# A change to a kernel

A Trainium2 kernel in raw Bass. Each change is traced through the code before it is run; then its result is given, and at the end why.

## The inputs

From the reference program:

~~~python
D_MODEL = 1024
BATCH = 1
SEQ = 512
DEPTH = 2
DEC_BATCH = 8
DEC_SEQ = 1
PAST_LEN = 4096
PAGE_SIZE = 128
F32 = jnp.float32
EPS = 1e-6
N_EVEN = (DEPTH + 1) // 2
N_ODD = DEPTH // 2
H_RET = 4
DK_RET = D_MODEL // 8
DV_RET = 2 * DK_RET
RET_CHUNK = 128
H_DIFF = 4
DH_DIFF = D_MODEL // 16
DV_DIFF = 2 * DH_DIFF
Q_BLOCK = 128
ROPE_THETA = 10000.0
RET_QK = H_RET * DK_RET
RET_V = H_RET * DV_RET
DIFF_QK = H_DIFF * 2 * DH_DIFF
DIFF_V = H_DIFF * DV_DIFF
EVEN_IN = 2 * RET_QK + 2 * RET_V + 2 * DIFF_QK + DIFF_V
EVEN_MIX = RET_V + DIFF_V
EVEN_SPLITS = (RET_QK, 2 * RET_QK, 2 * RET_QK + RET_V, 2 * RET_QK + 2 * RET_V,
               2 * RET_QK + 2 * RET_V + DIFF_QK, 2 * RET_QK + 2 * RET_V + 2 * DIFF_QK)
GMLP_E = 3 * D_MODEL
GMLP_GROUPS = 8
GMLP_CHUNK = 128
D_FF = 4 * D_MODEL
kernel_name = "hybrid_retention_diffattn_gmlp_decode_step"
~~~

The reference program's inputs, by name, type and shape:

~~~text
x_prompt: float32 [1, 512, 1024]
x_sample: float32 [8, 1, 1024]
state_ret: float32 [1, 8, 4, 128, 256]
cache_k: float32 [1, 320, 128, 4, 128]
cache_v: float32 [1, 320, 128, 4, 128]
page_table: int32 [8, 32]
rms_mix_g: float32 [2, 1024]
rms_ffn_g: float32 [2, 1024]
w_ffn_up: float32 [2, 1024, 4096]
w_ffn_down: float32 [2, 4096, 1024]
w_in_even: float32 [1, 1024, 4608]
w_out_even: float32 [1, 1536, 1024]
q_norm_g: float32 [1, 64]
k_norm_g: float32 [1, 64]
lam_q1: float32 [1, 64]
lam_k1: float32 [1, 64]
lam_q2: float32 [1, 64]
lam_k2: float32 [1, 64]
subln_g: float32 [1, 128]
w_in_odd: float32 [1, 1024, 6144]
ln_v_g: float32 [1, 3072]
ln_v_b: float32 [1, 3072]
w_s: float32 [1, 8, 128, 128]
b_s: float32 [1, 8, 128]
w_out_odd: float32 [1, 3072, 1024]
~~~

## The kernel

This version passes the check below. Parts that the changes do not touch are left out, as marked.

~~~python
import math
from contextlib import ExitStack
import concourse.bass as bass
import numpy as np
from concourse import mybir
DT = mybir.dt
F32, F32R, I32 = DT.float32, DT.float32r, DT.int32
ACT = mybir.ActivationFunctionType
ALU = mybir.AluOpType
AXX = mybir.AxisListType.X
P = 128
D = 1024
SEQ = 512
NS = 8
T = SEQ + NS
HALF = T // 2
KD = D // P
NT = SEQ // P
D_FF, E_G = 4096, 3072
PAST, PAGE = 4096, 128
NPAGES = PAST // PAGE
EPS = 1e-6
H = 4
DKR, DVR = 128, 256
DH = 64
# ... lines 26 to 28 left out
KC, CW = 4, 256
AHEAD = 3
N_IN, N_V = 18, 12
IN_COLS = ([3072 + CW * i for i in range(6)] + [CW * i for i in range(4)]
           + [c + CW * h for h in range(H) for c in (1024, 2048)])
PHASES = {}
def _phases():
    at = 0
# ... lines 37 to 40 left out
        PHASES[name] = (at, groups, macros)
# ... lines 42 to 46 left out
MID = ["up00", "up01", "u0", "u1", "up10", "up11"]
MID0 = {n: 2 * sum(PHASES[m][2] for m in MID[:i]) for i, n in enumerate(MID)}
GP = 2
# ... lines 50 to 56 stand in the diff
def kv_step(j):
    out = []
    if j < NG:
# ... lines 60 to 67 stand in the diff
        out.append(("soft3", j // GPS - 1))
    v = j - LAG
    if v >= 0:
# ... lines 71 to 76 stand in the diff
    for m in ROPED:
# ... lines 78 to 85 stand in the diff
        if 2 <= i < len(UNITS) + 2:
            after[at].append(("dB", i - 2))
        if 1 <= i < len(UNITS) + 1:
# ... lines 89 to 93 left out
    for h in range(H):
        line = [(11 + 2 * h, t) for t in range(NT + 1)] + [(12 + 2 * h, 0)]
        for i, at in enumerate(line):
            if i >= 2:
                after[at].append(("rC", h, i - 2))
            if 1 <= i < NT + 1:
                after[at].append(("rB", h, i - 1))
# ... lines 101 to 111 stand in the diff
    return after
AFTER = plan()
ORDER = [s for m in range(N_IN + 1) for t in range(NT + 1) for s in AFTER[m, t]]
TURN_FILL = {s: i for i, s in enumerate([s for s in ORDER if s[0] in ("turn", "dB")])}
OUT_FILL = {s: i for i, s in enumerate([s for s in ORDER if s[0] in ("qb", "snew", "dB", "rB", "pvT")])}
def constants():
    f = np.float32
    i = np.arange(P)
    ident = np.eye(P, dtype=f)
    causal = np.greater_equal(i[None, :], i[:, None]).astype(f)
# ... lines 122 to 128 stand in the diff
    g = np.array(GAMMA, np.float64)
    xi = np.ones((P, NT + 1, H))
# ... lines 131 to 141 stand in the diff
def wait(eng, sem, value):
    if isinstance(value, int) and value <= 0:
        return
    eng.wait_ge(sem, value)
# ... lines 146 to 163 left out
class Chain:
    def __init__(self, eng, sem):
        self.eng, self.sem, self.n = eng, sem, 0
    def __call__(self, ins):
        self.n += 1
        ins.then_inc(self.sem, 1)
        self.eng.wait_ge(self.sem, self.n)
class Chunk:
    def __init__(self, first, per, i, off):
        self.n = first + off + per * i
        self.slot = (first + off) % 4
        self.landed = 16 * ((first + off) // 2 + 1) + 8 * per * i
# ... lines 176 to 182 stand in the diff
            def __init__(self, start, end=None):
                self.at, self.end = (start + 31) & ~31, end or LIMIT
            def __call__(self, name, shape, dt=F32):
                tile = nc.alloc_sbuf_tensor_at(name, shape, dt, offset=self.at)
                self.at = (self.at + 4 * int(np.prod(shape[1:])) + 31) & ~31
                assert self.at <= self.end + 31, (name, self.at - self.end)
                return tile
        r = Region(nc.sbuf_base)
# ... lines 191 to 197 stand in the diff
        xg_hi = r("xg_hi", [P, KD, T], F32R)
        xg_lo = r("xg_lo", [P, KD, T], F32R)
        ones = r("ones", [P, P])
# ... lines 201 to 208 left out
        rstdB = r("rstdB", [P, T])
        sq = r("sq", [P, 2, T])
        sqsum = r("sqsum", [P, T])
# ... lines 212 to 224 stand in the diff
        rkn = r("rkn", [P, NT, 512])
        pq = r("pq", [P, 2, 512])
        aT = r("aT", [P, 512])
        over1 = r.at
        qT = r("qT", [P, H, SEQ])
        kT = r("kT", [P, H, SEQ])
        dvn = r("dvn", [P, NT, 512])
        over2 = r.at
# ... lines 233 to 244 stand in the diff
        vst = r("vst", [81, P])
        r = Region(over1, over2)
        ro = r("ro", [P, NT, 1024])
# ... lines 248 to 263 left out
        OTs, pn, zp, vTs, snw = (tiny[:, 64 * i:64 * i + 64] for i in range(5))
        rr = tiny[:, 320:340]
        mxm, nmx, zz, rz, rsd, mv = (tiny[:, 340 + 2 * i:342 + 2 * i] for i in range(6))
        dn4, so4, so4r = tiny[:, 352:356], tiny[0:NS, 356:360], tiny[0:NS, 360:364]
# ... lines 268 to 274 stand in the diff
        tmp2 = r("tmp2", [P, 2, T])
        bst5 = r("bst5", [P, 5, N_V, 6])
        sTs = r("sTs", [P, 24, NS])
# ... lines 278 to 291 left out
        wsr = r("wsr", [P, 8, P])
# ... lines 293 to 298 left out
        ps = ctx.enter_context(nc.psum_tensor("ps", [P, 8, 512], F32))
        NAT, PV, PAIR, TURN, OUT = (0, 1), (2, 3), (4, 5), 6, 7
# ... lines 301 to 304 left out
        def sem(name):
            return ctx.enter_context(nc.semaphore(name))
        const_loaded, x_loaded, vec_loaded, row_loaded, pt_loaded = (
            sem(n) for n in ("const_loaded", "x_loaded", "vec_loaded", "row_loaded", "pt_loaded"))
        raw_loaded = [sem(f"raw_loaded{i}") for i in range(2)]
        hi_made, lo_made, chunk_multiplied = sem("hi_made"), sem("lo_made"), sem("chunk_multiplied")
        xg_hi_made, xg_lo_made = sem("xg_hi_made"), sem("xg_lo_made")
        nat_ready, nat_read, acc_read = sem("nat_ready"), sem("nat_read"), sem("acc_read")
        sq_made, sq_summed = sem("sq_made"), sem("sq_summed")
        stat_ready, root_made, rstd_made = sem("stat_ready"), sem("root_made"), sem("rstd_made")
        mid_made, mid_hi_made, mid_lo_made, gelu_made = (
            sem(n) for n in ("mid_made", "mid_hi_made", "mid_lo_made", "gelu_made"))
        pro_turned, pro_copied, pro_root, pro_set = (sem(n) for n in ("pro_turned", "pro_copied", "pro_root", "pro_set"))
        lam_sums, lam_exps, lam_made = sem("lam_sums"), sem("lam_exps"), sem("lam_made")
        act_chain, dve_chain = sem("act_chain"), sem("dve_chain")
        turn_ready, turn_read, out_ready, out_read, pair_ready = (
            sem(n) for n in ("turn_ready", "turn_read", "out_ready", "out_read", "pair_ready"))
# ... lines 322 to 327 stand in the diff
        row_max, all_max, shifted, exped, o_copied, snew_rows = (
            sem(n) for n in ("row_max", "all_max", "shifted", "exped", "o_copied", "snew_rows"))
        d_max, d_exp, d_mixed, d_sq, d_ss, d_root, d_done = (
            sem(n) for n in ("d_max", "d_exp", "d_mixed", "d_sq", "d_ss", "d_root", "d_done"))
        r_masked, r_state, r_stats, r_root, r_done, ret_stored = (
            sem(n) for n in ("r_masked", "r_state", "r_stats", "r_root", "r_done", "ret_stored"))
        s_zeroed, s_turned, s_placed, k_masked, outer_ready, state_made, s_out = (
            sem(n) for n in ("s_zeroed", "s_turned", "s_placed", "k_masked", "outer_ready", "state_made", "s_out"))
        s0_loaded = [sem(f"s0_loaded{i}") for i in range(2)]
        s0_stored = [sem(f"s0_stored{i}") for i in range(2)]
        so_stats, so_root, so_done = sem("so_stats"), sem("so_root"), sem("so_done")
        f_z, f_squared, f_ss, f_root, f_done = (sem(n) for n in ("f_z", "f_squared", "f_ss", "f_root", "f_done"))
        mix_ready, mix_hi, mix_lo = sem("mix_ready"), sem("mix_hi"), sem("mix_lo")
# ... lines 341 to 343 left out
        ein_ready, ein_read, lnrow_used, gate_loaded, lnb_loaded = (
            sem(n) for n in ("ein_ready", "ein_read", "lnrow_used", "gate_loaded", "lnb_loaded"))
        y_turned, y_copied, stored = sem("y_turned"), sem("y_copied"), sem("stored")
        SCALE = float(DH) ** -0.5
# ... lines 348 to 357 left out
        def lo(dve, c):
            if isinstance(c.n, int) and c.n >= CHUNKS:
                return
            dve.wait_ge(hi_made, c.n + 1)
            dve.tensor_tensor(w_lo[:, c.slot], raw[:, c.slot % 2], w_hi[:, c.slot].bitcast(F32),
                              ALU.subtract).then_inc(lo_made, 1)
        def multiplied(name, mac):
            c0, groups, _ = PHASES[name]
# ... lines 366 to 368 left out
        def _(sp):
            sp.dma_start(cst[:, :], consts).then_inc(const_loaded, 16)
            for row, v in ((0, rms_mix_g), (16, rms_ffn_g), (32, ln_v_g), (56, ln_v_b), (80, subln_g)):
                n = int(np.prod(v.shape)) // P
                sp.dma_start(vst[row:row + n, :], v.rearrange("l (k p) -> (l k) p", p=P)).then_inc(vec_loaded, 16)
            sp.dma_start(xss[:, :], xs_dram).then_inc(x_loaded, 16)
            sp.dma_start(xst[:, :, :], x_prompt[0].rearrange("(t p) d -> p t d", p=P)).then_inc(x_loaded, 16)
            def chunk_in(c, w, g, at):
# ... lines 377 to 385 stand in the diff
                    for mm in range(per):
                        for g in range(groups):
                            chunk_in(Chunk(c0, groups * per, i, groups * mm + g), w, g, CW * per * i + CW * mm)
                repeat(sp, macros // per, step, first=1)
            def mlp(layer):
                for h in range(2):
                    stream(f"up{layer}{h}", w_ffn_up[layer][:, 2048 * h:2048 * h + 2048], 2)
                    stream(f"dn{layer}{h}", w_ffn_down[layer][2048 * h:2048 * h + 2048, :], 2)
            stream("oe", w_out_even[0], 4)
            mlp(0)
            stream("v", w_in_odd[0][:, E_G:2 * E_G], 2)
            for h in range(2):
                stream(f"u{h}", w_in_odd[0][:, 1536 * h:1536 * h + 1536], 2)
                stream(f"oo{h}", w_out_odd[0][1536 * h:1536 * h + 1536, :], 4)
            mlp(1)
# ... lines 401 to 408 stand in the diff
                sp.wait_ge(s0_stored[i], 16 * NS // 2)
        @block.gpsimd
        def _(pool):
            pool.memset(ones[:, :], 1.0).then_inc(pro_set, 1)
            pool.dma_start(ptb[:, :], page_table.rearrange("s n -> (s n)").unsqueeze(0)).then_inc(pt_loaded, 16)
            pool.dma_start(sug[:, :], subln_g[0].partition_broadcast(P)).then_inc(row_loaded, 16)
            for i, v in enumerate((q_norm_g, k_norm_g)):
# ... lines 416 to 439 stand in the diff
                if n == 0:
                    wait(pool, stat_ready, e - 1)
                    pool.tensor_copy(sqsum[:, :], sq[:, k % 2, :]).then_inc(sq_summed, 1)
                else:
                    pool.wait_ge(sq_summed, k)
                    pool.tensor_tensor(sqsum[:, :], sqsum[:, :], sq[:, k % 2, :], ALU.add).then_inc(sq_summed, 1)
# ... lines 446 to 465 left out
            def gate(half):
                name = f"u{half}"
                def make(b, n):
                    pool.wait_ge(gelu_made, n + (MID0[name] - MID0["u0"] + 1))
                    wait(pool, mid_lo_made, n + (MID0[name] - 1))
# ... lines 471 to 478 left out
            pool.wait_ge(ret_stored, 16 * H)
            for n in range(KD):
                add_square(1, n)
# ... lines 482 to 488 stand in the diff
                           ).then_inc(gate_loaded, 16)
            pool.dma_start(lnrow[:, :], ln_v_g[0].partition_broadcast(NS)).then_inc(gate_loaded, 16)
            pool.wait_ge(lnrow_used, 1)
# ... lines 492 to 498 left out
        def _(act):
# ... lines 500 to 519 left out
            act.activation(rootN, ssN, ACT.Sqrt, scale=1.0 / D, bias=EPS).then_inc(pro_root, 1)
            act.wait_ge(lam_sums, 1)
            act.activation(lamv[:, 2:4], lamv[:, 0:2], ACT.Exp).then_inc(lam_exps, 1)
            def evacuate(m, t):
# ... lines 524 to 529 left out
                func = ACT.Copy
                if m in ROPED:
                    i = ROPED.index(m)
# ... lines 533 to 539 stand in the diff
                    dst = dvn[:, t, cols] if t < NT else svs[:, cols]
                else:
                    h, gate = (m - 10) // 2, (m - 10) % 2
                    cols = slice(DVR * h, DVR * h + DVR)
                    if gate:
                        func = ACT.Silu
                        if t < NT:
                            wait(act, r_done, NT * (h - 1) + t + 1)
                        dst = sg[:, t, :] if t < NT else srg[:, cols]
                    else:
# ... lines 550 to 559 left out
                        dst = rv[:, 1 - h % 2, t, :] if t < NT else srv[:, cols]
                act.activation(dst, src, func, scale=rstdN[rows, t:t + 1]).then_inc(nat_read, 1)
            def act_step(step):
                kind, i = step[0], step[1] if len(step) > 1 else None
                if kind == "rope" and i < 4:
                    n = ROPED.index(i)
                    act.wait_ge(nat_read, 5 * (i + 1))
                    wait(act, roped, n)
                    act.activation(swp[:, :, :], stg[:, n % 3], ACT.Square).then_inc(rope_squared, 1)
                    act.wait_ge(rope_summed, n + 1)
                    act.activation(rr, rr, ACT.Sqrt, scale=1.0 / DH, bias=EPS).then_inc(rope_rooted, 1)
                elif kind == "turn":
                    hh = step[2]
                    act.wait_ge(turn_ready, TURN_FILL[step] + 1)
                    dst = {0: qT, 2: kT, 6: rqT, 8: rkT}[i & ~1][:, 2 * (i % 2) + hh, :]
                    act.activation(dst, ps[:, TURN, :], ACT.Copy).then_inc(turn_read, 1)
                    if i in (2, 3) and hh == 1:
# ... lines 577 to 583 stand in the diff
                elif kind == "qb":
                    wait(act, k_scored, GPS * (i - 1))
                    act.wait_ge(out_ready, OUT_FILL[step] + 1)
                    act.activation(Qb[:, i % 2, :], ps[:, OUT, :], ACT.Copy).then_inc(out_read, 1)
                elif kind == "snew":
                    act.wait_ge(out_ready, OUT_FILL[step] + 1)
# ... lines 590 to 601 stand in the diff
                    q = UNITS[i][0]
                    nk = P * (q + 1)
                    act.wait_ge(d_max, i + 1)
                    if i:
                        act.wait_ge(turn_ready, TURN_FILL["dB", i - 1] + 1)
                    for m in range(2):
                        e = act.activation(pq[:, m, 0:nk], ps[:, PAIR[m], 0:nk], ACT.Exp, bias=nmx[:, m:m + 1],
                                           scale=SCALE, accum_out=zz[:, m:m + 1])
# ... lines 610 to 724 left out
            c0, _, macros = PHASES["v"]
            def v_step(i):
                for mm in range(2):
# ... lines 728 to 732 left out
                    for t in range(NT + 1):
                        if t < NT:
                            act.wait_ge(nat_ready, NT * mac + (NT * N_IN + t + 1))
# ... lines 736 to 738 left out
                        dst = vn[:, t, span(CW * mac, CW)] if t < NT else vs[:, span(CW * mac, CW)]
                        act.activation(dst, ps[rows, t, 0:CW], ACT.Gelu, scale=rstdN[rows, t:t + 1]).then_inc(nat_read, 1)
# ... lines 741 to 744 left out
            act.wait_ge(R_ready, 1)
            act.activation(RB[:, 0:4, :], ps[:, 7, :].rearrange("p (g t) -> p g t", g=4), ACT.Copy)
# ... lines 747 to 753 stand in the diff
            mlp(1, 3, None)
            for k in range(KD):
# ... lines 756 to 758 left out
            for i in range(2):
                act.wait_ge(y_turned, KD + 1 + i)
                act.activation(yss[:, 512 * i:512 * i + 512], ps[0:NS, 4 + i, :], ACT.Copy).then_inc(y_copied, 1)
        @block.vector
        def _(dve):
# ... lines 764 to 785 left out
            def rope_step(m):
# ... lines 787 to 817 left out
                chain(dve.tensor_tensor(xa[:, :, 1, :], xa[:, :, 1, :], sa[:, :, 1, :], ALU.add))
                if not diff:
                    dec = (C["xi"] if m < 8 else C["kd"]).rearrange("p (t h) -> p t h", h=H)[:, :, 2 * (m % 2):2 * (m % 2) + 2]
# ... lines 821 to 826 stand in the diff
                dve.tensor_copy(row[:, cols], x[0:NS, NT, :]).then_inc(roped, 1)
            def dve_step(step):
                kind, i = step[0], step[1] if len(step) > 1 else None
                if kind == "rope":
# ... lines 831 to 865 stand in the diff
                    for m in range(2):
                        last = dve.tensor_reduce(mxm[:, m:m + 1], ps[:, PAIR[m], 0:nk], AXX, ALU.max)
                    chain(last)
                    wait(dve, d_exp, i)
                    dve.tensor_scalar(nmx, mxm, -SCALE, None, ALU.mult).then_inc(d_max, 1)
# ... lines 871 to 896 left out
                    dve.tensor_tensor(scm[:, :], ps[:, PAIR[0], 0:P], C["causal"], ALU.mult).then_inc(r_masked, 1)
# ... lines 898 to 907 left out
                elif kind == "rB":
                    c = NT * step[1] + step[2]
                    dve.wait_ge(out_ready, OUT_FILL[step] + 1)
                    dve.tensor_copy(onat[:, :], ps[:, OUT, 0:DVR]).then_inc(out_read, 1)
                    dve.wait_ge(out_read, OUT_FILL[step] + 1)
                    chain(dve.bn_stats(bst, onat[:, :]))
                    wait(dve, r_root, c)
                    dve.bn_aggr(mv, bst).then_inc(r_stats, 1)
                elif kind == "rC":
# ... lines 917 to 920 left out
                    out = ro[:, n, DVR * h:DVR * h + DVR]
                    chain(dve.tensor_scalar(out, onat[:, :], mv[:, 0:1], rsd[:, 1:2], ALU.subtract, ALU.mult))
# ... lines 923 to 935 stand in the diff
            def mask_keys(s):
                wait(dve, outer_ready, s - 1)
                dve.tensor_scalar(kmask[:, s % 2, :], srk, ident[0:NS, s:s + 1], None, ALU.mult).then_inc(k_masked, 1)
# ... lines 939 to 1019 left out
            def expand(name, gelu, e=None):
                c0, groups, macros = PHASES[name]
                def step(i):
                    for mm in range(2):
# ... lines 1024 to 1029 left out
                        for b in range(2):
                            n = 4 * i + 2 * mm + b
                            wait(dve, mid_made, n + (MID0[name] - 1))
# ... lines 1033 to 1038 left out
                repeat(dve, macros // 2, step, first=1)
            def mlp(layer, e, following):
                expand(f"up{layer}0", False, e)
# ... lines 1042 to 1047 stand in the diff
            def v_step(i):
                for mm in range(2):
                    splits(c0, 4, i, 2 * mm)
# ... lines 1051 to 1054 left out
                    for t in range(NT + 1):
                        dve.wait_ge(nat_read, 5 * mac + (5 * N_IN + t + 1))
# ... lines 1057 to 1072 left out
            dve.wait_ge(v_root, 1)
            chain(dve.reciprocal(lnr, lnr))
            for t in range(NT):
# ... lines 1076 to 1082 stand in the diff
            dve.wait_ge(R_copied, 1)
            def gate_block(c):
                g = c // 3
# ... lines 1086 to 1089 left out
                dve.scalar_tensor_tensor(blk, ps[:, 1 + c % 4, :].rearrange("p (t c) -> p t c", t=NT),
                                         vecs[:, LG + c:LG + c + 1], tb[:, c % 2, :].unsqueeze(1).broadcast_to([P, NT, P]),
                                         ALU.mult, ALU.add).then_inc(ein_read, 1)
# ... lines 1093 to 1106 left out
        def _(pe):
# ... lines 1108 to 1122 left out
            def natural(m_chunks, t, bank):
                tok = slice(P * t, P * t + (P if t < NT else NS))
                out = ps[0:P if t < NT else NS, bank, 0:CW]
                for g in range(2):
                    for k in range(KC):
                        kk, slot = KC * g + k, m_chunks[g].slot
# ... lines 1129 to 1136 left out
            def pe_step(step):
                kind, i = step[0], step[1] if len(step) > 1 else None
# ... lines 1139 to 1146 left out
                elif kind == "qb":
                    pe.wait_ge(roped, 2)
                    wait(pe, out_read, OUT_FILL[step])
                    pe.matmul(ps[:, OUT, :], ident[0:NS, i:i + 1].broadcast_to([NS, P]), sqs, start=True, stop=True
                              ).then_inc(out_ready, 1)
                elif kind == "snew":
                    pe.wait_ge(snew_rows, 1)
                    wait(pe, out_read, OUT_FILL[step])
                    pe.matmul(ps[:, OUT, 0:64], ones[0:NS, :], sexp, start=True, stop=True).then_inc(out_ready, 1)
# ... lines 1156 to 1174 stand in the diff
                    q, h = UNITS[i]
                    nk = P * (q + 1)
                    if i == 0:
                        pe.wait_ge(turn_read, TURN_FILL["turn", 3, 1] + 1)
                    wait(pe, d_exp, i)
                    for m in range(2):
                        rows, out = slice(DH * m, DH * m + DH), ps[:, PAIR[m], 0:nk]
                        pe.matmul(out, qT[rows, h, P * q:P * q + P], kT[rows, h, 0:nk], start=True, stop=False,
                                  skip_group_check=True)
                        last = pe.matmul(ps[:, PAIR[m], nk - P:nk], ident, C["hide"], start=False, stop=True,
                                         skip_group_check=True)
# ... lines 1186 to 1273 left out
            def wide(name, per, src_hi, src_lo, ready, counts, e=None, first=1):
                c0, groups, macros = PHASES[name]
                def step(i):
                    for mm in range(per):
                        s = mm % 2
                        wait(pe, acc_read, 2 * per * i + (BLOCK0[name] + 2 * mm - 2))
                        for g in range(groups):
# ... lines 1281 to 1283 left out
                            for blk in range(2):
                                for k in range(KC):
                                    for hf in range(2):
                                        tok = slice(HALF * hf, HALF * hf + HALF)
                                        out = ps[:, 4 * s + 2 * blk + hf, 0:HALF]
                                        kk, cols = KC * g + k, slice(P * blk, P * blk + P)
# ... lines 1290 to 1293 left out
                                        mm_ = pe.matmul(out, wl, xh, start=False, stop=kk == KC * groups - 1,
                                                        skip_group_check=True)
# ... lines 1296 to 1301 left out
            def squares(e):
                pe.wait_ge(sq_summed, KD * e)
                pe.wait_ge(acc_read, BLOCK0[{1: "up00", 2: "u0", 3: "up10"}[e]])
                if e == 2:
                    for t in range(NT + 1):
                        rows = P if t < NT else NS
                        pe.matmul(ps[0:rows, 5, t:t + 1], sqsum[:, P * t:P * t + rows], ones[:, 0:1], start=True, stop=True,
                                  skip_group_check=True)
# ... lines 1310 to 1320 left out
            c0, _, macros = PHASES["v"]
            def v_step(i):
                for mm in range(2):
                    mac = 2 * i + mm
                    cs = [Chunk(c0, 4, i, 2 * mm + g) for g in range(2)]
                    pe.wait_ge(lo_made, cs[1].n + 1)
                    for t in range(NT + 1):
                        if isinstance(mac, int) and mac == 0:
                            pe.wait_ge(xg_lo_made, KD * 3)
                            pe.wait_ge(acc_read, BLOCK0["u0"])
                        else:
                            pe.wait_ge(nat_read, 5 * mac + (5 * N_IN - 5 + t + 1))
                        natural(cs, t, t)
                        if isinstance(mac, int) and mac == 0 and t == 1:
# ... lines 1335 to 1341 stand in the diff
            pe.wait_ge(ws_masked, 1)
            pe.wait_ge(nat_read, 5 * (N_IN + N_V))
            for g in range(8):
# ... lines 1345 to 1348 left out
            for c in range(24):
                wait(pe, ein_read, c - 3)
# ... lines 1351 to 1355 left out
            for c in range(24):
                last = pe.matmul(ps[:, 5, NS * c:NS * c + NS], vs[:, P * c:P * c + P], dg[:, c // 3, :], start=True, stop=True,
                                 skip_group_check=True)
# ... lines 1359 to 1377 left out
_INS = ["x_prompt", "x_sample", "state_ret", "cache_k", "cache_v", "page_table", "rms_mix_g", "rms_ffn_g", "w_ffn_up",
        "w_ffn_down", "w_in_even", "w_out_even", "q_norm_g", "k_norm_g", "lam_q1", "lam_k1", "lam_q2", "lam_k2", "subln_g",
        "w_in_odd", "ln_v_g", "ln_v_b", "w_s", "b_s", "w_out_odd"]
# ... lines 1381 to 1387 stand in the diff
        arrays[f"in_{name}"] = a
# ... lines 1389 to 1394 stand in the diff
~~~

## The check

Each version is built for the chip and then run in the instruction-level simulator with its race detector on. The run must end, and the outputs must be finite and agree with the reference within bounds. A version can fail by a data race, a semaphore race, a deadlock, NaN or inf, wrong values, a read of memory that it has not written, or a refusal by the build. The simulator fills memory that was never written with NaN and refuses most reads of bytes that still belong to an earlier tile.

## Change 1, to the kernel above

~~~diff
--- before.py
+++ after.py
@@ -50,7 +50,7 @@
 GPS = NPAGES // GP
 NG = NS * GPS
 LAG = GPS + 2
-KSLOTS, VSLOTS = 2, 2
+KSLOTS, VSLOTS = 3, 3
 STEPS = NG + LAG
 ROPED = (0, 1, 2, 3, 6, 7, 8, 9)
 UNITS = [(q, h) for q in range(NT) for h in range(H)]
@@ -60,8 +60,8 @@
         out.append(("K", j))
         if (j + 1) % GPS == 0:
             out.append(("soft1", j // GPS))
-            if j // GPS + 2 < NS:
-                out.append(("qb", j // GPS + 2))
+        if j >= GPS and j % GPS == 4 and j // GPS + 1 < NS:
+            out.append(("qb", j // GPS + 1))
     if j >= GPS and j % GPS == 0 and j // GPS <= NS:
         out.append(("soft2", j // GPS - 1))
     if j >= GPS and j % GPS == 1 and j // GPS <= NS:
@@ -71,6 +71,8 @@
         out.append(("V", v))
         if (v + 1) % GPS == 0:
             out.append(("pvT", v // GPS))
+    if 0 <= v + 1 < NG:
+        out.append(("split", v + 1))
     return out
 def plan():
     after = {(m, t): [] for m in range(N_IN + 1) for t in range(NT + 1)}
@@ -78,8 +80,8 @@
         after[m + 1, 0].append(("rope", m))
         after[m + 2, 0].append(("turn", m, 0))
         after[m + 2, 1].append(("turn", m, 1))
-    after[3, 1].append(("qb", 0))
-    after[3, 2].append(("qb", 1))
+    after[2, 3].append(("qb", 0))
+    after[2, 4].append(("qb", 1))
     after[4, 1].append(("snew",))
     slots = [(m, t) for m in range(6, 11) for t in range(NT + 1)]
     for i, at in enumerate(slots):
@@ -101,11 +103,12 @@
             if i < NT:
                 after[at].append(("rA", h, i))
     step = 0
-    for m in range(4, N_IN):
+    for m in range(3, N_IN):
         for t in range(NT + 1):
             for _ in range(2):
-                after[m, t] += kv_step(step)
-                step += 1
+                if step < STEPS:
+                    after[m, t] += kv_step(step)
+                    step += 1
     while step < STEPS:
         after[N_IN, NT] += kv_step(step)
         step += 1
@@ -122,7 +125,7 @@
     hide = np.where(i[None, :] > i[:, None], f(-1e30), f(0)).astype(f)
     pos = np.concatenate([np.arange(SEQ), np.full(P, PAST)]).astype(f)
     def tables(d):
-        inv = (f(1.0) / np.power(f(10000.0), np.arange(0, d, 2, dtype=f) / f(d)).astype(f)).astype(f)
+        inv = (f(1.0) / np.power(10000.0, np.arange(0, d, 2) / d).astype(f)).astype(f)
         ang = (pos[:, None] * inv[None, :]).astype(f)
         return tuple(fn(ang).astype(f).reshape(NT + 1, P, d // 2).transpose(1, 0, 2).reshape(P, -1)
                      for fn in (np.cos, np.sin))
@@ -131,11 +134,12 @@
     kd = np.full((P, NT + 1, H), DKR ** -0.5)
     xi[:, :NT] = (g[None, :] ** (i[:, None] + 1.0))[:, None]
     kd[:, :NT] *= (g[None, :] ** -(i[:, None] + 1.0))[:, None]
-    parts = [ident, causal, hide, *tables(DKR), *tables(DH), xi.reshape(P, -1).astype(f), kd.reshape(P, -1).astype(f)]
+    fold = np.equal(i[:, None] % NS, np.arange(NS)[None, :]).astype(f)
+    parts = [ident, causal, hide, fold, *tables(DKR), *tables(DH), xi.reshape(P, -1).astype(f), kd.reshape(P, -1).astype(f)]
     return np.concatenate(parts, axis=1).astype(f)
 CONST_AT = {}
 NCONST = 0
-for _n, _w in (("ident", P), ("causal", P), ("hide", P), ("cosr", 5 * 64), ("sinr", 5 * 64), ("cosd", 5 * 32),
+for _n, _w in (("ident", P), ("causal", P), ("hide", P), ("fold", NS), ("cosr", 5 * 64), ("sinr", 5 * 64), ("cosd", 5 * 32),
                ("sind", 5 * 32), ("xi", 20), ("kd", 20)):
     CONST_AT[_n] = (NCONST, _w)
     NCONST += _w
@@ -176,7 +180,7 @@
 def build(nc, x_prompt, x_sample, state_ret, cache_k, cache_v, page_table, rms_mix_g, rms_ffn_g, w_ffn_up, w_ffn_down,
           w_in_even, w_out_even, q_norm_g, k_norm_g, lam_q1, lam_k1, lam_q2, lam_k2, subln_g, w_in_odd, ln_v_g,
           ln_v_b, w_s, b_s, w_out_odd, consts,
-          y_prompt, y_sample, ret_prompt, ret_sample, k_prompt, v_prompt, k_sample, v_sample, gv_sample):
+          y_prompt, y_sample, ret_prompt, ret_sample, k_prompt, v_prompt, k_sample, v_sample, gv_sample, x_kept):
     with ExitStack() as ctx:
         LIMIT = nc.sbuf_usable_end
         class Region:
@@ -191,7 +195,9 @@
         cst = r("cst", [P, NCONST])
         C = {n: cst[:, a:a + w] for n, (a, w) in CONST_AT.items()}
         ident = C["ident"]
+        x_at = r.at
         xT = r("xT", [P, KD, T])
+        x_end = r.at
         raw = r("raw", [P, 2, KC, CW])
         w_hi = r("w_hi", [P, 4, KC, CW], F32R)
         w_lo = r("w_lo", [P, 4, KC, CW], F32R)
@@ -212,13 +218,15 @@
         base = r.at
         r = Region(shared, base)
         swp = r("swp", [P, 5, CW])
-        osb = r("osb", [NS, 512])
+        osb = r("osb", [2 * NS, 512])
         gqk = r("gqk", [P, 2, DH])
         sug = r("sug", [P, P])
         r = Region(base)
-        kbuf = r("kbuf", [P, KSLOTS, GP, 512])
-        vbuf = r("vbuf", [P, VSLOTS, GP, 512])
-        Sc = r("Sc", [P, 3, NPAGES + 1, 8])
+        vat = r.at + (KSLOTS - 1) * GP * 2048
+        kbuf = [r(f"kbuf{i}", [P, GP, 512]) for i in range(KSLOTS - 1)]
+        vbuf = [r(f"vbuf{i}", [P, GP, 512]) for i in range(VSLOTS - 1)]
+        Sc = r("Sc", [P, 2, NPAGES + 1, 8])
+        Ps = r("Ps", [P, 2, NPAGES, 2 * NS], F32R)
         Qb = r("Qb", [P, 2, 512])
         rqT = r("rqT", [P, H, SEQ])
         rkT = r("rkT", [P, H, SEQ])
@@ -233,12 +241,21 @@
         stg = r("stg", [P, 3, 5, CW])
         r.at = over2 + 4 * 4096
         end2 = r.at
-        smp = r("smp", [NS, 5, 512])
-        sqs, sks, svs, srq, srk = (smp[:, i, :] for i in range(5))
-        tiny = r("tiny", [P, 560])
+        smp = r("smp", [NS, 4, 512])
+        sqs, sks, svs, srq = (smp[:, i, :] for i in range(4))
+        srk = sks
+        tiny = r("tiny", [P, 490])
         doN = r("doN", [P, NT, 512])
         srg = r("srg", [NS, 1024])
         ptb = r("ptb", [1, NS * NPAGES], I32)
+        r = Region(x_at, x_end)
+        kbuf.append(r(f"kbuf{KSLOTS - 1}", [P, GP, 512]))
+        vbuf.append(r(f"vbuf{VSLOTS - 1}", [P, GP, 512]))
+        v_hi = r("v_hi", [P, 2, GP, 512], F32R)
+        r = Region(vat)
+        v_lo = [r(f"v_lo{i}", [P, GP, 512], F32R) for i in range(VSLOTS - 1)]
+        r = Region(x_at + GP * 2048, x_end)
+        v_lo.append(r(f"v_lo{VSLOTS - 1}", [P, GP, 512], F32R))
         r = Region(over1, over2)
         xst = r("xst", [P, NT, D])
         xss = r("xss", [NS, D])
@@ -268,7 +285,7 @@
         bst, bso, mvo = tiny[:, 364:370], tiny[0:NS, 370:394], tiny[0:NS, 394:402]
         mx8, mxa = tiny[:, 402:410], tiny[:, 410:418]
         snat, sexp = tiny[0:NS, 418:426], tiny[0:NS, 426:490]
-        zi = tiny[:, 490:554]
+        zi = tiny[:, 426:490]
         fo, fq, fr = snw[:, 0:32], snw[:, 32:64], zp[:, 0:32]
         r = Region(base)
         tmp1 = r("tmp1", [P, 2, T])
@@ -322,6 +339,8 @@
         k_loaded = [sem(f"k_loaded{i}") for i in range(KSLOTS)]
         v_loaded = [sem(f"v_loaded{i}") for i in range(VSLOTS)]
         k_scored, v_used = sem("k_scored"), sem("v_used")
+        v_hi_made, v_lo_made, p_hi_made, p_lo_made = (sem(n) for n in ("v_hi_made", "v_lo_made", "p_hi_made", "p_lo_made"))
+        x_saved, x_back = sem("x_saved"), sem("x_back")
         rope_squared, rope_summed, rope_rooted, roped = (
             sem(n) for n in ("rope_squared", "rope_summed", "rope_rooted", "roped"))
         k_stored, v_stored = sem("k_stored"), sem("v_stored")
@@ -377,9 +396,45 @@
                 wait(sp, lo_made, c.n - 1)
                 rows = w.rearrange("(g k p) n -> g p k n", k=KC, p=P)[g]
                 sp.dma_start(raw[:, c.slot % 2], rows[:, :, span(at, CW)]).then_inc(raw_loaded[c.slot % 2], 16)
-            for m, col in enumerate(IN_COLS):
-                for g in range(2):
-                    chunk_in(Chunk(0, 0, 0, 2 * m + g), w_in_even[0], g, col)
+            def page(dst, cache, s, n, done):
+                at = s * NPAGES + n
+                pg = sp.value_load(ptb[0:1, at:at + 1], min_val=0, max_val=cache.shape[1] - 1)
+                sp.dma_start(dst, cache[0][bass.ds(pg, 1)].rearrange("a t h d -> (a t) (h d)")).then_inc(done, 16)
+            def keys_in(j):
+                wait(sp, k_scored, j - KSLOTS + 1)
+                for i in range(GP):
+                    page(kbuf[j % KSLOTS][:, i, :], cache_k, j // GPS, GP * (j % GPS) + i, k_loaded[j % KSLOTS])
+            def values_in(v):
+                wait(sp, v_used, v - VSLOTS + 1)
+                for i in range(GP):
+                    page(vbuf[v % VSLOTS][:, i, :], cache_v, v // GPS, GP * (v % GPS) + i, v_loaded[v % VSLOTS])
+            def in_chunk(c):
+                if c < 2 * N_IN:
+                    chunk_in(Chunk(0, 0, 0, c), w_in_even[0], c % 2, IN_COLS[c // 2])
+            for c in range(AHEAD + 2):
+                in_chunk(c)
+            sp.wait_ge(pro_copied, 10)
+            sp.dma_start(x_kept, xT[:, :, :]).then_inc(x_saved, 16)
+            sp.wait_ge(pt_loaded, 16)
+            for j in range(KSLOTS - 1):
+                keys_in(j)
+            sp.wait_ge(xg_lo_made, KD)
+            sp.wait_ge(x_saved, 16)
+            keys_in(KSLOTS - 1)
+            for v in range(VSLOTS):
+                values_in(v)
+            for m in range(N_IN + 1):
+                for t in range(NT + 1):
+                    if m < N_IN and t in (1, 3):
+                        in_chunk(2 * m + AHEAD + 2 + t // 2)
+                    for step in AFTER[m, t]:
+                        if step[0] == "K" and step[1] + KSLOTS < NG:
+                            keys_in(step[1] + KSLOTS)
+                        if step[0] == "V" and step[1] + VSLOTS < NG:
+                            values_in(step[1] + VSLOTS)
+            sp.wait_ge(v_used, NG)
+            sp.wait_ge(k_scored, NG)
+            sp.dma_start(xT[:, :, :], x_kept).then_inc(x_back, 16)
             def stream(name, w, per):
                 c0, groups, macros = PHASES[name]
                 def step(i):
@@ -401,8 +456,8 @@
             sp.wait_ge(y_copied, 10)
             sp.dma_start(y_prompt[0].rearrange("(t p) d -> p t d", p=P), yst[:, :, :]).then_inc(stored, 16)
             sp.dma_start(y_sample.rearrange("s l d -> s (l d)"), yss[:, :]).then_inc(stored, 16)
-            sp.wait_ge(stored, 16 * 5)
-            sp.wait_ge(k_stored, 32)
+            sp.wait_ge(stored, 16 * 4)
+            sp.wait_ge(k_stored, 48)
             sp.wait_ge(v_stored, 16)
             sp.wait_ge(ret_stored, 16 * H)
             for i in range(2):
@@ -416,24 +471,21 @@
                 pool.dma_start(gqk[:, i, :], v[0].partition_broadcast(P)).then_inc(row_loaded, 16)
             for i, v in enumerate((lam_q1, lam_q2, lam_k1, lam_k2)):
                 pool.dma_start(pq[:, 0, DH * i:DH * i + DH], v[0].partition_broadcast(P)).then_inc(row_loaded, 16)
-            pool.wait_ge(pt_loaded, 16)
-            def page(dst, cache, s, n, done):
-                at = s * NPAGES + n
-                pg = pool.value_load(ptb[0:1, at:at + 1], min_val=0, max_val=cache.shape[1] - 1)
-                pool.dma_start(dst, cache[0][bass.ds(pg, 1)].rearrange("a t h d -> (a t) (h d)")).then_inc(done, 16)
-            for j in range(STEPS):
-                if j < NG:
-                    wait(pool, k_scored, j - KSLOTS + 1)
-                    for i in range(GP):
-                        page(kbuf[:, j % KSLOTS, i, :], cache_k, j // GPS, GP * (j % GPS) + i, k_loaded[j % KSLOTS])
-                if j >= GPS and j % GPS == 0 and j // GPS <= NS:
-                    pool.wait_ge(row_max, j // GPS)
-                    pool.partition_all_reduce(mxa, mx8, P, bass.bass_isa.ReduceOp.max).then_inc(all_max, 1)
-                v = j - LAG + 1
-                if 0 <= v < NG:
-                    wait(pool, v_used, v - VSLOTS + 1)
-                    for i in range(GP):
-                        page(vbuf[:, v % VSLOTS, i, :], cache_v, v // GPS, GP * (v % GPS) + i, v_loaded[v % VSLOTS])
+            pool.wait_ge(lo_made, AHEAD)
+            for m in range(N_IN + 1):
+                if m < N_IN:
+                    lo(pool, Chunk(0, 0, 0, 2 * m + AHEAD))
+                for t in range(NT + 1):
+                    for kind, i, *_ in [s + (0,) for s in AFTER[m, t]]:
+                        if kind == "soft1":
+                            pool.wait_ge(row_max, i + 1)
+                            pool.partition_all_reduce(mxa, mx8, P, bass.bass_isa.ReduceOp.max).then_inc(all_max, 1)
+                        elif kind == "split":
+                            pool.wait_ge(v_hi_made, i + 1)
+                            pool.tensor_tensor(v_lo[i % VSLOTS][:, :, :], vbuf[i % VSLOTS][:, :, :],
+                                               v_hi[:, i % 2].bitcast(F32), ALU.subtract).then_inc(v_lo_made, 1)
+                if m < N_IN:
+                    lo(pool, Chunk(0, 0, 0, 2 * m + 1 + AHEAD))
             def add_square(e, n):
                 k = KD * (e - 1) + n
                 pool.wait_ge(sq_made, k + 1)
@@ -482,7 +534,8 @@
             mlp(0)
             for n in range(KD):
                 add_square(2, n)
-            pool.dma_start(wsr[:, :, :], w_s[0].rearrange("g t s -> t g s")).then_inc(gate_loaded, 16)
+            for g in (0, 4):
+                pool.dma_start(wsr[:, g:g + 4, :], w_s[0, g:g + 4].rearrange("g t s -> t g s")).then_inc(gate_loaded, 16)
             pool.dma_start(bsB[:, :, :].rearrange("p g t -> p (g t)"),
                            b_s[0].rearrange("g t -> (g t)").partition_broadcast(P)).then_inc(gate_loaded, 16)
             pool.dma_start(w00[:, :], w_s[0][:, 0, 0].partition_broadcast(NS), allow_slow_non_contiguous=True
@@ -533,7 +586,7 @@
                     if t == 0 and i >= 3:
                         act.wait_ge(turn_ready, TURN_FILL["turn", ROPED[i - 3], 1] + 1)
                         if ROPED[i - 3] in (2, 3):
-                            act.wait_ge(k_stored, 32)
+                            act.wait_ge(k_stored, 48)
                     dst = stg[rows, i % 3, t, :]
                 elif m in (4, 5):
                     cols = slice(CW * (m - 4), CW * (m - 4) + CW)
@@ -577,7 +630,7 @@
                         act.dma_start(k_prompt[0, 0].rearrange("(t p) h d -> p t (h d)", p=P)[:, :, CW * (i - 2):CW * (i - 1)],
                                       stg[:, i % 3, 0:NT, :]).then_inc(k_stored, 16)
                     if i == 3 and hh == 1:
-                        act.dma_start(k_sample[0].rearrange("s l h d -> s (l h d)"), sks).then_inc(stored, 16)
+                        act.dma_start(k_sample[0].rearrange("s l h d -> s (l h d)"), sks).then_inc(k_stored, 16)
                     if i == 6 and hh == 0:
                         act.dma_start(v_prompt[0, 0].rearrange("(t p) h d -> p t (h d)", p=P), dvn[:, :, :]).then_inc(v_stored, 16)
                         act.dma_start(v_sample[0].rearrange("s l h d -> s (l h d)"), svs).then_inc(stored, 16)
@@ -590,12 +643,20 @@
                     act.activation(snw, ps[:, OUT, 0:64], ACT.Copy).then_inc(out_read, 1)
                 elif kind == "soft2":
                     act.wait_ge(shifted, i + 1)
-                    act.activation(Sc[:, i % 3], Sc[:, i % 3], ACT.Exp, scale=SCALE).then_inc(exped, 1)
+                    act.activation(Sc[:, i % 2], Sc[:, i % 2], ACT.Exp, scale=SCALE).then_inc(exped, 1)
+                elif kind == "soft3":
+                    act.wait_ge(exped, i + 1)
+                    wait(act, v_used, GPS * (i - 1))
+                    act.activation(Ps[:, i % 2, :, 0:NS], Sc[:, i % 2, 0:NPAGES, :], ACT.Copy).then_inc(p_hi_made, 1)
+                elif kind == "split":
+                    act.wait_ge(v_loaded[i % VSLOTS], 16 * GP * (i // VSLOTS + 1))
+                    wait(act, v_used, i - 1)
+                    act.activation(v_hi[:, i % 2], vbuf[i % VSLOTS][:, :, :], ACT.Copy).then_inc(v_hi_made, 1)
                 elif kind == "pvT":
                     act.wait_ge(v_used, GPS * (i + 1))
                     if i:
                         act.wait_ge(out_ready, OUT_FILL["pvT", i - 1] + 1)
-                    act.activation(osb[:, :], ps[0:NS, PV[i % 2], :], ACT.Copy).then_inc(o_copied, 1)
+                    act.activation(osb[:, :], ps[0:2 * NS, PV[i % 2], :], ACT.Copy).then_inc(o_copied, 1)
                     act.wait_ge(out_ready, OUT_FILL[step] + 1)
                     act.activation(OTs[:, 8 * i:8 * i + 8], ps[:, OUT, 0:8], ACT.Copy).then_inc(out_read, 1)
                 elif kind == "dE":
@@ -747,7 +808,7 @@
             act.activation(RB[:, 4:8, :], ps[:, 0, :].rearrange("p (g t) -> p g t", g=4), ACT.Copy).then_inc(R_copied, 1)
             act.wait_ge(vs_done, 1)
             act.dma_start(gv_sample[0].rearrange("s l e -> s (l e)"), vs[:, :]).then_inc(stored, 16)
-            act.wait_ge(stored, 48)
+            act.wait_ge(stored, 32)
             for h in range(2):
                 expand(f"u{h}", True, g_hi)
                 project(f"oo{h}", 4, 3 if h else None)
@@ -821,6 +882,8 @@
                     x4 = x.rearrange("p t (h c) -> p t h c", h=2)
                     chain(dve.tensor_tensor(x4, x4, dec.unsqueeze(3).broadcast_to([P, 5, 2, DKR]), ALU.mult))
                 cols = slice(CW * (m % 2), CW * (m % 2) + CW)
+                if m == 8:
+                    dve.wait_ge(k_stored, 48)
                 if m >= 8:
                     dve.tensor_copy(rkn[:, :, cols], x[:, 0:NT, :])
                 row = {0: sqs, 2: sks, 6: srq, 8: srk}[m & ~1]
@@ -831,35 +894,38 @@
                     rope_step(i)
                 elif kind == "snew":
                     dve.wait_ge(roped, 4)
-                    chain(dve.tensor_tensor(osb[:, :], sqs, sks, ALU.mult))
-                    chain(dve.tensor_reduce(snat, osb[:, :].rearrange("p (a b) -> p a b", b=DH), AXX, ALU.add))
+                    chain(dve.tensor_tensor(osb[0:NS, :], sqs, sks, ALU.mult))
+                    chain(dve.tensor_reduce(snat, osb[0:NS, :].rearrange("p (a b) -> p a b", b=DH), AXX, ALU.add))
                     dve.tensor_tensor(sexp.rearrange("p (s c) -> p s c", s=NS), snat.unsqueeze(1).broadcast_to([NS, NS, 8]),
                                       ident[0:NS, 0:NS].unsqueeze(2).broadcast_to([NS, NS, 8]), ALU.mult).then_inc(snew_rows, 1)
                 elif kind == "K":
                     s, g, slot = i // GPS, i % GPS, i % KSLOTS
                     if g == 0:
                         dve.wait_ge(out_read, OUT_FILL["qb", s] + 1)
-                        wait(dve, v_used, GPS * (s - 2))
+                        wait(dve, p_lo_made, s - 1)
                     dve.wait_ge(k_loaded[slot], 16 * GP * (i // KSLOTS + 1))
-                    kk = kbuf[:, slot]
+                    kk = kbuf[slot][:, :, :]
                     chain(dve.tensor_tensor(kk, kk, Qb[:, s % 2, :].unsqueeze(1).broadcast_to([P, GP, 512]), ALU.mult))
-                    dve.tensor_reduce(Sc[:, s % 3, GP * g:GP * g + GP, :].rearrange("p a b -> p (a b)"),
+                    dve.tensor_reduce(Sc[:, s % 2, GP * g:GP * g + GP, :].rearrange("p a b -> p (a b)"),
                                       kk.rearrange("p a (b c) -> p (a b) c", c=DH), AXX, ALU.add).then_inc(k_scored, 1)
                 elif kind == "soft1":
                     dve.wait_ge(k_scored, GPS * (i + 1))
                     dve.wait_ge(out_read, OUT_FILL["snew",] + 1)
-                    chain(dve.tensor_copy(Sc[:, i % 3, NPAGES, :], snw[:, 8 * i:8 * i + 8]))
+                    chain(dve.tensor_copy(Sc[:, i % 2, NPAGES, :], snw[:, 8 * i:8 * i + 8]))
                     wait(dve, all_max, i)
-                    dve.tensor_reduce(mx8, Sc[:, i % 3].rearrange("p n c -> p c n"), AXX, ALU.max).then_inc(row_max, 1)
+                    dve.tensor_reduce(mx8, Sc[:, i % 2].rearrange("p n c -> p c n"), AXX, ALU.max).then_inc(row_max, 1)
                 elif kind == "soft2":
                     dve.wait_ge(all_max, i + 1)
-                    dve.tensor_tensor(Sc[:, i % 3], Sc[:, i % 3], mxa.unsqueeze(1).broadcast_to([P, NPAGES + 1, 8]),
+                    dve.tensor_tensor(Sc[:, i % 2], Sc[:, i % 2], mxa.unsqueeze(1).broadcast_to([P, NPAGES + 1, 8]),
                                       ALU.subtract).then_inc(shifted, 1)
                 elif kind == "soft3":
                     dve.wait_ge(exped, i + 1)
-                    dve.tensor_copy(pn[:, 8 * i:8 * i + 8], Sc[:, i % 3, NPAGES, :])
-                    chain(dve.tensor_reduce(zp[:, 8 * i:8 * i + 8], Sc[:, i % 3, 0:NPAGES, :].rearrange("p n c -> p c n"),
-                                            AXX, ALU.add))
+                    dve.tensor_copy(pn[:, 8 * i:8 * i + 8], Sc[:, i % 2, NPAGES, :])
+                    dve.tensor_reduce(zp[:, 8 * i:8 * i + 8], Sc[:, i % 2, 0:NPAGES, :].rearrange("p n c -> p c n"),
+                                      AXX, ALU.add)
+                    dve.wait_ge(p_hi_made, i + 1)
+                    dve.tensor_tensor(Ps[:, i % 2, :, NS:2 * NS], Sc[:, i % 2, 0:NPAGES, :],
+                                      Ps[:, i % 2, :, 0:NS].bitcast(F32), ALU.subtract).then_inc(p_lo_made, 1)
                 elif kind == "dA":
                     nk = P * (UNITS[i][0] + 1)
                     dve.wait_ge(pair_ready, i + 1)
@@ -923,13 +989,9 @@
                     dve.wait_ge(nat_read, 5 * (11 + 2 * h) + n + 1)
                     dve.tensor_tensor(out, out, sg[:, n, :], ALU.mult).then_inc(r_done, 1)
             for m in range(N_IN + 1):
-                if m < N_IN:
-                    lo(dve, Chunk(0, 0, 0, 2 * m + AHEAD))
                 for t in range(NT + 1):
                     for step in AFTER[m, t]:
                         dve_step(step)
-                if m < N_IN:
-                    lo(dve, Chunk(0, 0, 0, 2 * m + 1 + AHEAD))
             dve.wait_ge(v_used, NG)
             dve.wait_ge(r_done, NT * H)
             dve.memset(qTm[:, :, :], 0.0).then_inc(s_zeroed, 1)
@@ -1042,6 +1104,8 @@
                 project(f"dn{layer}0", 2)
                 expand(f"up{layer}1", False)
                 project(f"dn{layer}1", 2, following)
+            dve.wait_ge(lo_made, 2 * N_IN + AHEAD)
+            dve.wait_ge(x_back, 16)
             project("oe", 4, 1)
             mlp(0, 1, 2)
             c0, _, macros = PHASES["v"]
@@ -1076,7 +1140,7 @@
                 dve.tensor_scalar(vn[:, t, :], vn[:, t, :], mvN[:, 2 * t:2 * t + 1], lnr[:, t:t + 1], ALU.subtract, ALU.mult
                                   ).then_inc(v_normed, 1)
             chain(dve.tensor_scalar(vs[:, :], vs[:, :], mvN[0:NS, 8:9], lnr[0:NS, 4:5], ALU.subtract, ALU.mult))
-            dve.wait_ge(gate_loaded, 16 * 4)
+            dve.wait_ge(gate_loaded, 16 * 5)
             dve.tensor_tensor(vs[:, :], vs[:, :], lnrow[:, :], ALU.mult).then_inc(lnrow_used, 1)
             chain(dve.tensor_tensor(dg[:, :, :], ident[0:NS, 0:NS].unsqueeze(1).broadcast_to([NS, 8, NS]),
                                     w00[:, :].unsqueeze(2).broadcast_to([NS, 8, NS]), ALU.mult))
@@ -1156,19 +1220,21 @@
                 elif kind == "V":
                     s, g, slot = i // GPS, i % GPS, i % VSLOTS
                     if g == 0:
-                        pe.wait_ge(exped, s + 1)
+                        pe.wait_ge(p_lo_made, s + 1)
                         wait(pe, o_copied, s - 1)
-                    pe.wait_ge(v_loaded[slot], 16 * GP * (i // VSLOTS + 1))
+                    pe.wait_ge(v_lo_made, i + 1)
                     for p in range(GP):
                         n = GP * g + p
-                        last = pe.matmul(ps[0:NS, PV[s % 2], :], Sc[:, s % 3, n, :], vbuf[:, slot, p, :],
-                                         start=n == 0, stop=n == NPAGES - 1)
+                        out, pp = ps[0:2 * NS, PV[s % 2], :], Ps[:, s % 2, n, :]
+                        pe.matmul(out, pp, v_hi[:, i % 2, p, :], start=n == 0, stop=False, skip_group_check=True)
+                        last = pe.matmul(out, pp, v_lo[slot][:, p, :], start=False, stop=n == NPAGES - 1,
+                                         skip_group_check=True)
                     last.then_inc(v_used, 1)
                 elif kind == "pvT":
                     pe.wait_ge(o_copied, i + 1)
                     wait(pe, out_read, OUT_FILL[step])
                     for h in range(H):
-                        last = pe.matmul(ps[:, OUT, 2 * h:2 * h + 2], osb[:, P * h:P * h + P], ident[0:NS, 2 * h:2 * h + 2],
+                        last = pe.matmul(ps[:, OUT, 2 * h:2 * h + 2], osb[:, P * h:P * h + P], C["fold"][0:2 * NS, 2 * h:2 * h + 2],
                                          start=True, stop=True)
                     last.then_inc(out_ready, 1)
                 elif kind == "dA":
@@ -1335,7 +1401,7 @@
                             squares(2)
             repeat(pe, macros // 2, v_step, first=1)
             pe.wait_ge(root_made, 2)
-            pe.wait_ge(gate_loaded, 16 * 4)
+            pe.wait_ge(gate_loaded, 16 * 5)
             for g in range(8):
                 last = turn(ps[:, 5 + g // 4, P * (g % 4):P * (g % 4) + P], wsr[:, g, :], P)
             last.then_inc(ws_turned, 1)
@@ -1381,7 +1447,7 @@
 def kernel(**inputs):
     import concourse.bacc as bacc
     from concourse.bass_utils import run_bass_kernel_spmd
-    nc = bacc.Bacc("TRN2", target_bir_lowering=False, num_devices=1, dynamic_dma_scratch_size=2048)
+    nc = bacc.Bacc("TRN2", target_bir_lowering=False, num_devices=1, dynamic_dma_scratch_size=1024)
     arrays, args = {}, []
     for name in _INS + ["consts"]:
         a = np.ascontiguousarray(inputs[name]) if name in inputs else constants()
@@ -1389,6 +1455,7 @@
         args.append(nc.dram_tensor(f"in_{name}", a.shape, mybir.dt.from_np(a.dtype), kind="ExternalInput").ap())
     for i, shape in enumerate(_OUTS):
         args.append(nc.dram_tensor(f"out_{i}", shape, F32, kind="ExternalOutput").ap())
+    args.append(nc.dram_tensor("x_kept", (P, KD, T), F32, kind="Internal").ap())
     build(nc, *args)
     r = run_bass_kernel_spmd(nc, [arrays], core_ids=[0])
     return tuple(r.results[0][f"out_{i}"] for i in range(len(_OUTS)))
~~~

### Trace

1. Diff inventory, in order.
   - Three slots for K and V; `qb` moved to j%16==4 and to (2,3),(2,4); new `split` steps; K/V plan begins at m=3.
   - The power in `inv` in float64; constant `fold` (8 columns); argument `x_kept`.
   - kbuf/vbuf become lists; Sc 3→2; new Ps, v_hi, v_lo; third slots lie over xT; smp 5→4 rows, tiny 560→490, zi moved, osb 16 rows.
   - New semaphores v_hi_made, v_lo_made, p_hi_made, p_lo_made, x_saved, x_back.
   - SP: page loads interleaved with `in_chunk`, then the xT restore. Pool: input `lo` calls, all-reduce, `split`.
   - ACT: soft3, split, pvT, k_stored 48, stored 32. DVE: Sc indices, soft3, input `lo` removed, waits on lo_made and x_back. PE: V as hi/lo matmuls, pvT through `fold`; gate_loaded 80. Scratch 1024; a DRAM tensor.

2. Plan numbers. GPS = 32/2 = 16, NG = 128, LAG = 18, STEPS = 146. From m=3 to 17 there are 15·5·2 = 150 places, so all steps fit, ten per m. Step j falls at m = 3 + j//10, t = (j%10)//2. Step 0 is (3,0), step 15 is (4,2), step 139 is (16,4), step 144 and step 145 are (17,2). V(v) is at j = v+18, so V(127) is at (17,2). split(v+1) is at j = v+18, so split(0) is at j=17 and split(127) at j=144.

3. Are the moved `qb` steps timely? qb 0 and 1 need `roped` 2; rope 1 is at (2,0), before (2,3). K(0) is at (3,0). qb 2 is at j=20 and waits k_scored 16, and K(32) uses it. qb 7 comes at j=100, K(112) uses it. soft1(0) at (4,2) needs snew from (4,1). These close.

4. Do the slots over xT fit and alias properly? xT holds 8·520·4 = 16640 bytes. kbuf2 4096 + vbuf2 4096 + v_hi 2·4096 = 16384, which fits. v_lo2 starts at x_at+4096 = vbuf2; `vat` = base+8192 = vbuf0. v_lo is thus written in place over vbuf after ACT read it into v_hi: `pool.wait_ge(v_hi_made, i + 1)` orders that. Equal start and extent, elementwise, so the in-place subtraction keeps its values.

5. Who reads xT before slot 2 is filled? SP saves it after `pro_copied` 10, then waits `xg_lo_made` KD and `x_saved` 16 before `keys_in(2)`. DVE waits x_back before `project("oe", 4, 1)`. Bytes are ordered on the printed lines.

6. Space: Sc 3168→2112, Ps +4096, smp −2048, tiny −256 (each size rounded up to 32), constants +32: +768 bytes net. The total cannot be formed from the printed lines; the smaller scratch points the other way.

7. Softmax split. ACT writes Ps hi after exped, with v_used 16(i−1) protecting the two-deep Ps; DVE writes lo after p_hi_made; PE waits p_lo_made s+1. K(g=0) of s waits p_lo_made s−1, which covers sample s−2 on the same Sc slot. v_hi slot i%2 is freed by v_used i−1. PE output has 16 rows, folded by i%8. Operands are SBUF, output PSUM, so no memory space is illegal for its engine. k_stored gets 32 from the prompt and 16 from the sample, 48, and SP's `stored` drops to 16·4; srk overwrites sks only after `k_stored` 48.

8. Chunk supply. SP issues chunks 0..4 first, then at (m,1) and (m,3) chunks 2m+5 and 2m+6. `in_chunk` has `if c < 2 * N_IN`, that is c < 36. At m=15 it issues 35 and skips 36; m=16 and 17 issue none. Chunk 36 is therefore the first of `stream("oe", ...)`.

9. Where is that stream? After `sp.wait_ge(v_used, NG)`, `sp.wait_ge(k_scored, NG)` and the restore. So raw data of chunk 36 is requested only once v_used is 128.

10. Who consumes chunks 36 to 38, and when? Pool: m=0 takes 3 and 4; m=15 takes 33 and 34; m=16 takes 35 at its start and 2·16+1+3 = 36 at its end; m=17 takes 37 at its start, 38 at its end. Total 39 matches DVE's `lo_made, 2 * N_IN + AHEAD`. `lo` first does `wait_ge(hi_made, c.n + 1)`, so at the end of m=16 Pool waits hi_made 37.

11. Can hi_made reach 37? The hi line of ACT is left out; it makes the high part from raw, and `landed` for chunk 36 is 16·(36//2+1) = 304 on raw_loaded[0]. Only chunks 0,2,…,34 have been loaded there: 18·16 = 288. A correct high part of chunk 36 cannot precede its load. `oe` begins at chunk 36, as 18 column blocks give two chunks each.

12. Does Pool still owe anything to v_used 128? Before the end of m=16 it has run steps up to j=139, so splits up to 139−17 = 122 and v_lo_made = 123. Splits 123 to 127 come at (17,0) to (17,2), after lo(36) and lo(37). PE's V(123) does `pe.wait_ge(v_lo_made, i + 1)` = 124. v_used stops at 123.

13. The cycle closes: SP waits v_used 128; PE's V(123) waits v_lo_made 124; Pool waits hi_made 37; that needs chunk 36 in raw, whose DMA SP has not issued. Might an earlier restore or a guard release it? `lo` returns early only for c.n >= CHUNKS, and 36 is the first of many later chunks. In the old SP code the streams followed the input chunks with no v_used wait, so the same look-ahead was harmless.

14. Could SP stall earlier? values_in(v+3) at V(v) waits v_used v+1. By then chunks up to 2m+5 or so are issued, while Pool and ACT at m need at most 2m+4, issued at (m−1,3). For middle trips, e.g. m=10, chunk 24 was issued at (9,3). No earlier block.

15. Weighing: the wait ring of step 13 arises on every schedule, near the end of the input projection. No printed access shows a race or wrong bytes before it. The run is expected to stop there with SP, Pool and PE waiting on each other.

Verdict before the run: it deadlocks (chance of passing: 4 in 100).

### Result

The version deadlocked.

~~~text
DeadlockException: Deadlock detected!
simulate(): machine quiescent with 34 timeline(s) still parked — deadlock:
  core 0 I-12134: parked on SemWait { wait: SyncWait { sync_type: semaphore, id: 140, ant_name: Some("k_loaded2"), wait_mode: sem_ge_imm, wait_value: Some(320), wait_reg: None }, receive_overhead_ns: 7 }
  core 0 I-1330: parked on SemWait { wait: SyncWait { sync_type: semaphore, id: 108, ant_name: Some("lo_made"), wait_mode: sem_ge_imm, wait_value: Some(15), wait_reg: None }, receive_overhead_ns: 0 }
  core 0 I-15424: parked on SemWait { wait: SyncWait { sync_type: semaphore, id: 147, ant_name: Some("v_lo_made"), wait_mode: sem_ge_imm, wait_value: Some(12), wait_reg: None }, receive_overhead_ns: 29 }
[cut]
~~~

## Trying a fix

`k_loaded2` 320 is DVE at K(29), `v_lo_made` 12 is PE at V(11), and `lo_made` 15 is SP at `in_chunk(16)`, placed at (5,3). SP waits for lo(14), which Pool runs after all steps of m=5. Pool's split(11) at (5,4) comes first and needs ACT's high part of values 11. SP issues `values_in(11)` and `keys_in(29)` only at j=26, in (5,3), behind that chunk. The new page and chunk order on SP closes this ring. The repair tried here puts the pages of (m,3) before chunk 2m+6. Moving only Pool's `lo` earlier likely fails, since it waits for `hi_made`, and ACT makes that high part after its own steps of m. Steps 8 to 13 hold a second ring; chunks 36 to 40 must precede the `v_used` wait, and the stream must skip them.

~~~diff
--- before.py
+++ after.py
@@ -412,4 +412,7 @@
                 if c < 2 * N_IN:
                     chunk_in(Chunk(0, 0, 0, c), w_in_even[0], c % 2, IN_COLS[c // 2])
+                else:
+                    n, groups = c - 2 * N_IN, PHASES["oe"][1]
+                    chunk_in(Chunk(0, 0, 0, c), w_out_even[0], n % groups, CW * (n // groups))
             for c in range(AHEAD + 2):
                 in_chunk(c)
@@ -426,6 +429,6 @@
             for m in range(N_IN + 1):
                 for t in range(NT + 1):
-                    if m < N_IN and t in (1, 3):
-                        in_chunk(2 * m + AHEAD + 2 + t // 2)
+                    if m < N_IN and t in (1, NT):
+                        in_chunk(2 * m + AHEAD + 2 + t // NT)
                     for step in AFTER[m, t]:
                         if step[0] == "K" and step[1] + KSLOTS < NG:
@@ -441,5 +444,6 @@
                     for mm in range(per):
                         for g in range(groups):
-                            chunk_in(Chunk(c0, groups * per, i, groups * mm + g), w, g, CW * per * i + CW * mm)
+                            if name != "oe" or groups * mm + g >= AHEAD + 2:
+                                chunk_in(Chunk(c0, groups * per, i, groups * mm + g), w, g, CW * per * i + CW * mm)
                 repeat(sp, macros // per, step, first=1)
             def mlp(layer):
~~~

At (m,4) all pages that Pool, DVE and PE need through the end of m have been issued, so lo(2m+4) can run. Chunks 36 to 40 now precede the restore, and chunk 41 waits for `lo_made` 40, which DVE supplies after `x_back`. The skip rests on `oe` having one trip of four column blocks. A left-out ACT order or an unseen data race remains the main risk. Chance of passing: 77 in 100.

The patched version passed the check.

The run confirms that the three edits together end the run without deadlock and keep the outputs within bounds; the patched version was not run on a chip, and no hunk was run alone. The patch cures both rings and keeps the change; it gives up an earlier request for chunk 2m+6. That chunks 36 to 40 "must precede" the `v_used` wait is false: Pool's splits 123 to 127 follow only lo(36) and lo(37).

## Why change 1 failed

The rule comes from the code: one engine's instructions issue in program order, so a wait blocks every load behind it. Before the change these lines were protected because Pool issued the pages, SP issued the weight chunks and DVE ran the input `lo` calls. A chunk that waited for `lo_made` could not hold back a page. In m=4 the new order still escapes, because splits 0 to 2 use preloaded pages.

The second ring, which the first one hid, follows the same rule at the end of the loop. Pool takes chunks 36 and 37 before its last splits, so SP has to issue them before it waits for `v_used` NG. The old SP code had no such wait before the streams.

A chip would be harmed too: no timing satisfies these waits, and the Trainium skill on debugging hangs names an unsatisfiable set of semaphore waits as a usual cause.

The trace in hindsight. The verdict of a deadlock was right. The cause named was not the one reported: steps 8 to 13 followed a later ring, at chunk 36, while the run stopped in m=5.

Step 14, "No earlier block": false. It counted issued chunks but not SP's `lo_made` wait inside `in_chunk`, which at (5,3) stands in front of pages that Pool's earlier steps need. Step 15, the ring of step 13 "arises on every schedule" and the run "is expected to stop there": false. The run stopped at m=5 of 18, so it never reached chunk 36.

The chunk 36 ring recounts correctly from the printed lines, though no run stopped there. The patched version closes off both rings at once, so its pass does not test either one alone. The pass does settle what step 6 left open, that the layout fits, and the values agree with the reference.

To carry over. When two streams of loads are merged onto one issuing queue, check for each wait on that queue which steps precede the awaited increment, and whether any of them needs, directly or through another engine, a load queued behind the wait. Do this for the first trip past the preloaded slots as well as for the last.
